# Finer weight and activation loading in the first projection of the first FFN

A Trainium2 kernel in Tile, reviewed for correctness before it was run.

## The reference

~~~python
import math
import jax, jax.numpy as jnp
from jax import lax
import numpy as np
D_MODEL = 2048
BATCH = 1
SEQ = 256
DEPTH = 1
MEM_LEN = 256
D_FF = 5632
POOL_GROUPS = 4
POOL_GROUP_DIM = 128
POOL_WIDTH = POOL_GROUPS * POOL_GROUP_DIM
POOL_WINDOWS = (2, 4, 8, 16)
FOX_HEADS = 16
FOX_HEAD_DIM = 64
FOX_WIDTH = FOX_HEADS * FOX_HEAD_DIM
MEM_HEADS = 4
MEM_HEAD_DIM = 128
MEM_WIDTH = MEM_HEADS * MEM_HEAD_DIM
N_BRANCHES = 3
GATE_WIDTH = N_BRANCHES * D_MODEL
Q_BLOCK = 128
EPS = 1e-6
IN_SPLITS = (POOL_WIDTH, FOX_WIDTH, FOX_WIDTH, FOX_WIDTH, FOX_HEADS, MEM_WIDTH, GATE_WIDTH)
IN_WIDTH = sum(IN_SPLITS)
kernel_name = "hybrid_pool_fox_memxattn_macaron"
def rmsnorm(x, g):
    xf = x.astype(jnp.float32)
    y = xf * lax.rsqrt(jnp.mean(xf * xf, axis=-1, keepdims=True) + EPS)
    return (y * g.astype(jnp.float32)).astype(x.dtype)
def swiglu_half_ffn(x, norm_g, w_gate_up, w_down):
    h = rmsnorm(x, norm_g)
    gate, up = jnp.split(h @ w_gate_up, 2, axis=-1)
    return 0.5 * ((jax.nn.silu(gate) * up) @ w_down)
def causal_window_mean(u, w):
    S = u.shape[1]
    cs = jnp.cumsum(u.astype(jnp.float32), axis=1)
    lagged = jnp.pad(cs, ((0, 0), (w, 0), (0, 0)))[:, :S]
    count = jnp.minimum(jnp.arange(1, S + 1), w).astype(jnp.float32)
    return ((cs - lagged) / count[None, :, None]).astype(u.dtype)
def pool_mixer(u, pool_w, pool_scale):
    B, S, _ = u.shape
    groups = u.reshape(B, S, POOL_GROUPS, POOL_GROUP_DIM)
    pooled = jnp.stack([causal_window_mean(groups[:, :, g], POOL_WINDOWS[g])
                        for g in range(POOL_GROUPS)], axis=2)
    mixed = jnp.einsum('bsgc,gcd->bsgd', pooled - groups, pool_w)
    return mixed.reshape(B, S, POOL_WIDTH) * pool_scale
def forgetting_attention(q, k, v, log_f):
    B, S, H, Dh = q.shape
    c = jnp.cumsum(log_f, axis=1).transpose(0, 2, 1)
    scale = Dh ** -0.5
    outs = []
    for i in range(S // Q_BLOCK):
        q0, q1 = i * Q_BLOCK, (i + 1) * Q_BLOCK
        logits = jnp.einsum('bqhd,bkhd->bhqk', q[:, q0:q1], k[:, :q1]).astype(jnp.float32) * scale
        logits = logits + c[:, :, q0:q1, None] - c[:, :, None, :q1]
        causal = (q0 + jnp.arange(Q_BLOCK))[:, None] >= jnp.arange(q1)[None, :]
        logits = jnp.where(causal[None, None], logits, -jnp.inf)
        p = jax.nn.softmax(logits, axis=-1).astype(v.dtype)
        outs.append(jnp.einsum('bhqk,bkhd->bqhd', p, v[:, :q1]))
    return jnp.concatenate(outs, axis=1)
def memory_attention(q, k, v):
    scale = q.shape[-1] ** -0.5
    logits = jnp.einsum('bshd,bmhd->bhsm', q, k).astype(jnp.float32) * scale
    p = jax.nn.softmax(logits, axis=-1).astype(v.dtype)
    return jnp.einsum('bhsm,bmhd->bshd', p, v)
def setup_inputs(seed: int = 0) -> dict:
    key = jax.random.key(seed)
    ks = jax.random.split(key, 24)
    nrm = lambda k, shape, fan_in: jax.random.normal(k, shape, jnp.float32) * fan_in ** -0.5
    gain = lambda k, shape: 1.0 + 0.1 * jax.random.normal(k, shape, jnp.float32)
    L = DEPTH
    return {
        "x": jax.random.normal(ks[0], (BATCH, SEQ, D_MODEL), jnp.float32),
        "mem": jax.random.normal(ks[1], (BATCH, MEM_LEN, D_MODEL), jnp.float32),
        "ffn1_norm": gain(ks[2], (L, D_MODEL)),
        "ffn1_w_gate_up": nrm(ks[3], (L, D_MODEL, 2 * D_FF), D_MODEL),
        "ffn1_w_down": nrm(ks[4], (L, D_FF, D_MODEL), D_FF),
        "mix_norm": gain(ks[5], (L, D_MODEL)),
        "mem_norm": gain(ks[6], (L, D_MODEL)),
        "w_in": nrm(ks[7], (L, D_MODEL, IN_WIDTH), D_MODEL),
        "b_forget": 2.0 + 0.1 * jax.random.normal(ks[8], (L, FOX_HEADS), jnp.float32),
        "pool_w": nrm(ks[9], (L, POOL_GROUPS, POOL_GROUP_DIM, POOL_GROUP_DIM), POOL_GROUP_DIM),
        "pool_scale": gain(ks[10], (L, POOL_WIDTH)),
        "w_pool_up": nrm(ks[11], (L, POOL_WIDTH, D_MODEL), POOL_WIDTH),
        "fox_q_norm": gain(ks[12], (L, FOX_HEAD_DIM)),
        "fox_k_norm": gain(ks[13], (L, FOX_HEAD_DIM)),
        "w_fox_o": nrm(ks[14], (L, FOX_WIDTH, D_MODEL), FOX_WIDTH),
        "w_mem_kv": nrm(ks[15], (L, D_MODEL, 2 * MEM_WIDTH), D_MODEL),
        "mem_q_norm": gain(ks[16], (L, MEM_HEAD_DIM)),
        "mem_k_norm": gain(ks[17], (L, MEM_HEAD_DIM)),
        "w_mem_o": nrm(ks[18], (L, MEM_WIDTH, D_MODEL), MEM_WIDTH),
        "w_out": nrm(ks[19], (L, D_MODEL, D_MODEL), D_MODEL),
        "ffn2_norm": gain(ks[20], (L, D_MODEL)),
        "ffn2_w_gate_up": nrm(ks[21], (L, D_MODEL, 2 * D_FF), D_MODEL),
        "ffn2_w_down": nrm(ks[22], (L, D_FF, D_MODEL), D_FF),
    }
def reference(x, mem, ffn1_norm, ffn1_w_gate_up, ffn1_w_down, mix_norm, mem_norm, w_in,
              b_forget, pool_w, pool_scale, w_pool_up, fox_q_norm, fox_k_norm, w_fox_o,
              w_mem_kv, mem_q_norm, mem_k_norm, w_mem_o, w_out,
              ffn2_norm, ffn2_w_gate_up, ffn2_w_down):
    B, S, _ = x.shape
    M = mem.shape[1]
    split_idx = list(np.cumsum(IN_SPLITS)[:-1])
    for l in range(DEPTH):
        x = x + swiglu_half_ffn(x, ffn1_norm[l], ffn1_w_gate_up[l], ffn1_w_down[l])
        h = rmsnorm(x, mix_norm[l])
        u_pool, q_f, k_f, v_f, f_logit, q_m, gate_logit = jnp.split(h @ w_in[l], split_idx, axis=-1)
        y_pool = pool_mixer(u_pool, pool_w[l], pool_scale[l]) @ w_pool_up[l]
        q_f = rmsnorm(q_f.reshape(B, S, FOX_HEADS, FOX_HEAD_DIM), fox_q_norm[l])
        k_f = rmsnorm(k_f.reshape(B, S, FOX_HEADS, FOX_HEAD_DIM), fox_k_norm[l])
        v_f = v_f.reshape(B, S, FOX_HEADS, FOX_HEAD_DIM)
        log_f = jax.nn.log_sigmoid(f_logit.astype(jnp.float32) + b_forget[l].astype(jnp.float32))
        y_fox = forgetting_attention(q_f, k_f, v_f, log_f).reshape(B, S, FOX_WIDTH) @ w_fox_o[l]
        k_m, v_m = jnp.split(rmsnorm(mem, mem_norm[l]) @ w_mem_kv[l], 2, axis=-1)
        q_m = rmsnorm(q_m.reshape(B, S, MEM_HEADS, MEM_HEAD_DIM), mem_q_norm[l])
        k_m = rmsnorm(k_m.reshape(B, M, MEM_HEADS, MEM_HEAD_DIM), mem_k_norm[l])
        v_m = v_m.reshape(B, M, MEM_HEADS, MEM_HEAD_DIM)
        y_mem = memory_attention(q_m, k_m, v_m).reshape(B, S, MEM_WIDTH) @ w_mem_o[l]
        g_pool, g_fox, g_mem = jnp.split(jax.nn.sigmoid(gate_logit), N_BRANCHES, axis=-1)
        merged = g_pool * y_pool + g_fox * y_fox + g_mem * y_mem
        x = x + merged @ w_out[l]
        x = x + swiglu_half_ffn(x, ffn2_norm[l], ffn2_w_gate_up[l], ffn2_w_down[l])
    return x
_drawn_inputs = setup_inputs
def setup_inputs(seed=0):
    import zlib
    import numpy as np
    out = dict(_drawn_inputs(seed))
    spreads = {}
    factors = {'mem_norm': 7.967,
     'b_forget': 44.968,
     'fox_q_norm': 4.115,
     'fox_k_norm': 3.579,
     'mem_q_norm': 8.0,
     'mem_k_norm': 8.0,
     'pool_scale': 5.07,
     'ffn2_norm': 5.899}
    for name, (base, spread) in spreads.items():
        noise = np.random.default_rng([zlib.crc32(name.encode()), seed]).standard_normal(out[name].shape)
        drawn = base * np.exp(spread * noise) if base else spread * noise
        out[name] = __import__('jax').numpy.asarray(drawn.astype(out[name].dtype))
    for name, factor in factors.items():
        out[name] = (out[name] * factor).astype(out[name].dtype)
    return out
~~~

## The kernel before

This version passed the check below.

~~~python
from collections import deque
from contextlib import ExitStack
import concourse.bass as bass
import concourse.tile as tile
from concourse import mybir
from concourse._compat import with_exitstack
from concourse.masks import make_identity
F32 = mybir.dt.float32
F32R = mybir.dt.float32r
I32 = mybir.dt.int32
AF = mybir.ActivationFunctionType
ALU = mybir.AluOpType
AX = mybir.AxisListType
P = 128
T = 2
S = 256
D = 2048
KD = D // P
FF = 5632
NFC = FF // 512
DOWN = (2, 5, 8, 11, 14)
MIXED = (3, 0, 4, 1, 5, 2, 6, 7)
KF = FF // P
EPS = 1e-6
WINDOWS = (2, 4, 8, 16)
MASKED = -1e30
MAGIC = float(0x5F3759DF)
@with_exitstack
def hybrid_layer(
    ctx: ExitStack,
    tc: tile.TileContext,
    x,
    mem,
    ffn1_norm,
    ffn1_w_gate_up,
    ffn1_w_down,
    mix_norm,
    mem_norm,
    w_in,
    b_forget,
    pool_w,
    pool_scale,
    w_pool_up,
    fox_q_norm,
    fox_k_norm,
    w_fox_o,
    w_mem_kv,
    mem_q_norm,
    mem_k_norm,
    w_mem_o,
    w_out,
    ffn2_norm,
    ffn2_w_gate_up,
    ffn2_w_down,
    out,
):
    nc = tc.nc
    PSUM = bass.MemoryType.PSUM
    cp = ctx.enter_context(tc.tile_pool(name="cp", bufs=1))
    pp = ctx.enter_context(tc.tile_pool(name="pg", bufs=30))
    wp = ctx.enter_context(tc.tile_pool(name="wp", bufs=3))
    tp = ctx.enter_context(tc.tile_pool(name="tp", bufs=8))
    st = ctx.enter_context(tc.tile_pool(name="st", bufs=2))
    mp = ctx.enter_context(tc.tile_pool(name="mp", bufs=8, space=PSUM))
    dp = ctx.enter_context(tc.tile_pool(name="dp", bufs=1, space=bass.MemoryType.DRAM))
    side = deque()
    pause = [lambda: None]
    def tick():
        if side:
            side.popleft()()
    def drain():
        while side:
            tick()
    def page(shape, dtype, name):
        return pp.tile([P, *shape], dtype, tag="p", name=name)
    def pages(n, shape, dtype, name):
        return [page(shape, dtype, name) for _ in range(n)]
    def bank(name):
        return mp.tile([P, 512], F32, tag="m", name=name)
    def temp(shape, name, dtype=F32):
        return tp.tile([P, *shape], dtype, tag="t", name=name)
    def aux(shape, name):
        return mp.tile([P, *shape], F32, tag="m", name=name)
    xv = x[0].rearrange("(t p) d -> p t d", p=P)
    xc = pages(4, [T, 512], F32, "xc")
    def load_x(c0, n):
        tc.keep_in_program_order(
            nc.sync.dma_start(out=xc[c0 // 512][:, :, c0 % 512 : c0 % 512 + n], in_=xv[:, :, c0 : c0 + n])
        )
    load_x(0, 256)
    rows0 = cp.tile([16, P], F32, name="rows0")
    nc.scalar.dma_start(out=rows0, in_=ffn1_norm[0].rearrange("(k p) -> k p", p=P))
    warm = temp([512], "warm")
    nc.gpsimd.memset(warm, 0.0)
    act = st.tile([P, 1], F32, tag="act", name="act", bufs=1)
    nc.scalar.activation(act, warm[:, :1], AF.Silu)
    pwarm = aux([512], "pwarm")
    for _ in range(2):
        nc.tensor.matmul(pwarm, warm[:, :P], warm, start=True, stop=True)
    ident = cp.tile([P, P], F32, name="ident")
    make_identity(nc, ident)
    cols0 = cp.tile([P, 16], F32, name="cols0")
    pcols0 = aux([16], "pcols0")
    nc.tensor.transpose(pcols0, rows0, ident[:16, :16])
    nc.vector.tensor_copy(cols0, pcols0)
    tri = cp.tile([P, S], F32, name="tri")
    nc.gpsimd.memset(tri, 1.0)
    nc.gpsimd.affine_select(
        out=tri, in_=tri, pattern=[[1, S]], compare_op=ALU.is_ge, fill=0.0, base=0, channel_multiplier=-1
    )
    mask = cp.tile([P, P], F32, name="mask")
    nc.gpsimd.memset(mask, 0.0)
    nc.gpsimd.affine_select(
        out=mask, in_=mask, pattern=[[-1, P]], compare_op=ALU.is_ge, fill=MASKED, base=0, channel_multiplier=1
    )
    inv = cp.tile([P, 16], F32, name="inv")
    nc.gpsimd.iota(
        inv, pattern=[[1, 16]], base=1, channel_multiplier=0, allow_small_or_imprecise_dtypes=True
    )
    cols = cp.tile([P, 56], F32, name="cols")
    bforget = cp.tile([P, 16], F32, name="bforget")
    rows = cp.tile([56, P], F32, name="rows")
    def small_loads():
        nc.vector.reciprocal(inv, inv)
        for i, g in enumerate((mix_norm, mem_norm, ffn2_norm)):
            nc.scalar.dma_start(out=rows[16 * i : 16 * i + 16, :], in_=g[0].rearrange("(k p) -> k p", p=P))
        nc.scalar.dma_start(out=rows[48:52, :], in_=pool_scale[0].rearrange("(k p) -> k p", p=P))
        for i, g in enumerate((fox_q_norm, fox_k_norm)):
            for r in range(2):
                nc.scalar.dma_start(out=rows[52 + i : 53 + i, 64 * r : 64 * r + 64], in_=g)
        for i, g in enumerate((mem_q_norm, mem_k_norm)):
            nc.scalar.dma_start(out=rows[54 + i : 55 + i, :], in_=g)
        nc.scalar.dma_start(out=bforget, in_=b_forget[0].partition_broadcast(P))
    def small_cols():
        pcols = aux([56], "pcols")
        nc.tensor.transpose(pcols, rows, ident[:56, :56])
        nc.vector.tensor_copy(cols, pcols)
    G_FFN1 = cols0
    G_MIX, G_MEM, G_FFN2 = (cols[:, 16 * i : 16 * i + 16] for i in range(3))
    G_POOL = cols[:, 48:52]
    G_FQ, G_FK, G_MQ, G_MK = (cols[:, 52 + i : 53 + i] for i in range(4))
    def rsqrt(ss, n, scale, name):
        v = st.tile([P, n], F32, tag=f"v{n}", name=name + "v")
        nc.vector.tensor_scalar(v, ss, scale, EPS, ALU.mult, ALU.add)
        y = st.tile([P, n], F32, tag=f"y{n}", name=name + "y", bufs=3)
        a = st.tile([P, n], F32, tag=f"a{n}", name=name + "a")
        ai = a.bitcast(I32)
        nc.vector.tensor_scalar(ai, v.bitcast(I32), 1, None, ALU.logical_shift_right)
        nc.vector.tensor_scalar(y.bitcast(I32), ai, -1.0, MAGIC, ALU.mult, ALU.add)
        for _ in range(3):
            nc.vector.tensor_tensor(a, y, y, ALU.mult)
            nc.vector.scalar_tensor_tensor(a, a, -0.5, v, ALU.mult, ALU.mult)
            nc.vector.scalar_tensor_tensor(y, a, 1.5, y, ALU.add, ALU.mult)
        return y
    def split(dst, j0, nj, src, gain=None):
        h, lo = dst[:, j0 : j0 + nj, 0, :], dst[:, j0 : j0 + nj, 1, :]
        if gain is None:
            nc.scalar.activation(h, src, AF.Copy)
            nc.vector.tensor_tensor(lo, src, h.bitcast(F32), ALU.subtract)
        else:
            nc.scalar.activation(h, src, AF.Copy, scale=gain)
            nc.vector.scalar_tensor_tensor(lo, src, gain, h.bitcast(F32), ALU.mult, ALU.subtract)
    def to_lhs_part(tiles, jj, src, gains, name):
        dst = page([2, 2, S], F32R, name)
        tiles.append(dst)
        ps = aux([2, S], name)
        for j in range(2):
            for t in range(T):
                k = 2 * jj + j
                nc.tensor.transpose(ps[:, j, t * P : (t + 1) * P], src(t)[:, k * P : (k + 1) * P], ident)
        if gains is None or isinstance(gains, float):
            split(dst, 0, 2, ps, gains)
        else:
            for j in range(2):
                k = 2 * jj + j
                split(dst, j, 1, ps[:, j : j + 1, :], gains[:, k : k + 1])
    def to_lhs(tiles, src, gains, name):
        return [lambda jj=jj: to_lhs_part(tiles, jj, src, gains, name) for jj in range(2)]
    def lhs_of(tiles):
        return lambda k, part, t: tiles[k // 2][:, k % 2, part, t * P : (t + 1) * P]
    def form_page(forms, tiles, j):
        xp = tiles[j]
        v, f = temp([2, S], "fv"), temp([4, P], "ff")
        nc.vector.tensor_tensor(v, xp[:, :, 0, :].bitcast(F32), xp[:, :, 1, :].bitcast(F32), ALU.add)
        a12, a22, a11, a21 = (v[:, kk, t * P : (t + 1) * P] for kk in range(2) for t in range(T))
        nc.vector.tensor_tensor(f[:, 0, :], a21, a22, ALU.subtract)
        nc.vector.tensor_tensor(f[:, 1, :], f[:, 0, :], a11, ALU.subtract)
        nc.vector.tensor_tensor(f[:, 2, :], a11, a21, ALU.subtract)
        nc.vector.tensor_tensor(f[:, 3, :], f[:, 1, :], a12, ALU.add)
        dst = page([2, 4, P], F32R, "form")
        nc.scalar.activation(dst[:, 0, :, :], f, AF.Copy)
        nc.vector.tensor_tensor(dst[:, 1, :, :], f, dst[:, 0, :, :].bitcast(F32), ALU.subtract)
        forms[j] = dst
    def parts(n):
        return (
            wp.tile([P, n], F32R, tag="wh", name="wh", bufs=5),
            wp.tile([P, n], F32R, tag="wl", name="wl", bufs=5),
        )
    def cut(dst, src):
        nc.scalar.activation(dst[0], src, AF.Copy)
        nc.vector.tensor_tensor(dst[1], src, dst[0].bitcast(F32), ALU.subtract)
    def add_product(ps, sides, wt, col, start, stop):
        for q, (part, i) in enumerate(((0, 0), (1, 0), (0, 1))):
            nc.tensor.matmul(
                ps, sides[part], wt[i][:, col : col + 512], start=start and q == 0, stop=stop and q == 2
            )
    def pair_group(w, c0, c1, lhs, forms, order, seven=None, hook=None):
        seven = list(forms) if seven is None else seven
        at = [i for i, u in enumerate(order) if u in seven]
        acc, terms = {}, {}
        def into(key, last):
            if key not in acc:
                acc[key] = bank("mm")
                return acc[key], True, last
            return acc[key], False, last
        for i, u in enumerate(order):
            end = i == len(order) - 1
            if hook:
                hook(i, u)
            raw = wp.tile([P, 2, 2, 512], F32, tag="raw", name="raw")
            for n, cc in enumerate((c0, c1)):
                nc.sync.dma_start(
                    out=raw[:, n, :, :],
                    in_=w[2 * u * P : (2 * u + 2) * P, cc : cc + 512].rearrange("(k p) c -> p k c", p=P),
                )
            if u not in seven:
                for n in range(2):
                    wt = parts(1024)
                    cut(wt, raw[:, n, :, :].rearrange("p k c -> p (k c)"))
                    for t in range(T):
                        for kk in range(2):
                            ps, start, stop = into((t, n), end and kk == 1)
                            add_product(ps, [lhs(2 * u + kk, q, t) for q in range(2)], wt, kk * 512, start, stop)
                    if not at or i > at[-1] or 1 < i < at[0]:
                        tick()
                continue
            last = i == at[-1]
            s = raw.rearrange("p n k c -> p (n k) c")
            plain = parts(1024)
            cut(plain, s[:, 0:2, :].rearrange("p s c -> p (s c)"))
            ta, tb = page([2, 512], F32, "ta"), page([2, 512], F32, "tb")
            nc.vector.tensor_tensor(ta, s[:, 3:4, :].to_broadcast([P, 2, 512]), s[:, 1:3, :], ALU.add)
            ha = (page([1024], F32R, "hah"), page([1024], F32R, "hal"))
            cut(ha, ta.rearrange("p s c -> p (s c)"))
            plain2 = parts(512)
            cut(plain2, s[:, 2, :])
            nc.vector.tensor_tensor(tb[:, 0, :], ta[:, 0, :], s[:, 2, :], ALU.add)
            nc.vector.tensor_tensor(tb[:, 1, :], tb[:, 0, :], s[:, 0, :], ALU.add)
            hb = (page([1024], F32R, "hbh"), page([1024], F32R, "hbl"))
            cut(hb, tb.rearrange("p s c -> p (s c)"))
            fm = lambda m: [forms[u][:, q, m, :] for q in range(2)]
            xq = lambda kk, t: [lhs(2 * u + kk, q, t) for q in range(2)]
            for key, sides, wt, col in (
                ("p1", xq(1, 0), plain, 512),
                ((0, 0), xq(0, 0), plain, 0),
                ("p5", fm(0), ha, 0),
                ("p7", fm(2), ha, 512),
                ((0, 1), fm(3), plain2, 0),
                ("p6", fm(1), hb, 0),
                ((1, 0), xq(0, 1), hb, 512),
            ):
                ps, start, stop = into(key, last if isinstance(key, str) else end)
                add_product(ps, sides, wt, col, start, stop)
            if last:
                a, u3, u4, v = (temp([512], n) for n in ("ua", "u3", "u4", "uv"))
                nc.scalar.activation(a, acc["p1"], AF.Copy)
                nc.vector.tensor_tensor(u3, acc["p6"], a, ALU.add)
                nc.vector.tensor_tensor(u4, acc["p5"], u3, ALU.subtract)
                nc.vector.tensor_tensor(u3, acc["p7"], u3, ALU.add)
                nc.vector.tensor_tensor(v, acc["p5"], u3, ALU.subtract)
                terms = {(0, 0): a, (1, 0): u3, (0, 1): u4, (1, 1): v}
        return acc, terms
    def mm_group(w, c0, kt, lhs, cols=((0, 512),), before=None):
        ncol = sum(n for _, n in cols)
        per, half = 2048 // ncol, 1024 // ncol
        ps = [[bank("mm") for _ in cols] for _ in range(T)]
        cuts = [0, 1, 2, *range(4, kt + 1, per)] if before else [*range(0, kt, per), kt]
        for k0, k1 in zip(cuts, cuts[1:]):
            nk = k1 - k0
            raw = wp.tile([P, per, ncol], F32, tag="raw", name="raw")
            load = nc.sync.dma_start(
                out=raw[:, :nk, :],
                in_=w[k0 * P : (k0 + nk) * P, c0 : c0 + ncol].rearrange("(k p) c -> p k c", p=P),
            )
            if before:
                tc.keep_in_program_order(load)
            if before:
                before(k0)
            for h0 in range(0, nk, half):
                nh = min(half, nk - h0)
                wh, wl = (b.rearrange("p (k c) -> p k c", c=ncol) for b in parts(half * ncol))
                rv, hv, lv = raw[:, h0 : h0 + nh, :], wh[:, :nh, :], wl[:, :nh, :]
                nc.scalar.activation(hv, rv, AF.Copy)
                nc.vector.tensor_tensor(lv, rv, hv.bitcast(F32), ALU.subtract)
                for t in range(T):
                    for kk in range(nh):
                        k = k0 + h0 + kk
                        for i, (o, n) in enumerate(cols):
                            for q, (part, wt) in enumerate(((0, wh), (0, wl), (1, wh))):
                                nc.tensor.matmul(
                                    ps[t][i][:, :n],
                                    lhs(k, part, t),
                                    wt[:, kk, o : o + n],
                                    start=k == 0 and q == 0,
                                    stop=k == kt - 1 and q == 2,
                                )
                tick()
        return ps
    def sumsq(ss, t, c, src):
        junk = temp([512], "junk")
        return nc.scalar.activation(junk, src, AF.Square, accum_out=ss[:, t, c : c + 1])
    def row_rstd(ss, name):
        r = st.tile([P, T], F32, tag="rr", name=name + "r")
        nc.vector.tensor_reduce(r, ss, axis=AX.X, op=ALU.add)
        return rsqrt(r, T, 1.0 / D, name)
    def sums(acc, terms, n):
        return [[acc[t, n]] + ([terms[t, n]] if terms else []) for t in range(T)]
    class Stream:
        def __init__(self, views):
            self.views, self.cur = views, {}
        def load(self, c):
            self.cur[c] = page([T, 512], F32, "xr")
            nc.sync.dma_start(out=self.cur[c], in_=self.views[c])
        def added(self, c, ps):
            xr = self.cur.pop(c)
            for t in range(T):
                for one in ps[t]:
                    nc.vector.tensor_tensor(xr[:, t, :], one, xr[:, t, :], ALU.add)
            return xr
    def residual(old, gains, name):
        ss = st.tile([P, T, 4], F32, tag="ss", name=name + "ss")
        kept = dp.tile([4, P, T * 512], F32, name=name + "d")
        tiles, rs = [], []
        def cb(c, ps):
            xr = old.added(c, ps)
            side.extend(to_lhs(tiles, lambda t: xr[:, t, :], gains[:, 4 * c : 4 * c + 4], name))
            for t in range(T):
                sumsq(ss, t, c, xr[:, t, :])
            nc.sync.dma_start(out=kept[c], in_=xr.rearrange("p t n -> p (t n)"))
            if c == 3:
                rs.append(row_rstd(ss, name))
        return cb, tiles, rs, Stream([kept[c].rearrange("p (t n) -> p t n", t=T) for c in range(4)])
    def form_steps(forms, tiles, n=3):
        return [lambda j=j: form_page(forms, tiles, j) for j in range(n)]
    def ffn(lx, forms, rs, wgu, wd, stream, cb, before=None):
        hid, flat = [], {}
        hdram = dp.tile([NFC - 1, P, 4 * S], F32, tag="hd", name="hd", bufs=2)
        rh = st.tile([P, T], F32, tag="rh", name="rh")
        def put(c, hd):
            dst = []
            def turn(jj):
                if jj == 0:
                    dst.append(page([4, S], F32, "hf"))
                ps = aux([2, S], "hid")
                for j in range(2):
                    for t in range(T):
                        k = 2 * jj + j
                        nc.tensor.transpose(ps[:, j, t * P : (t + 1) * P], hd[t][:, k * P : (k + 1) * P], ident)
                nc.scalar.activation(dst[0][:, 2 * jj : 2 * jj + 2, :], ps, AF.Copy)
                if jj == 1:
                    nc.sync.dma_start(out=hdram[c], in_=dst[0].rearrange("p k s -> p (k s)"))
            return [lambda: turn(0), lambda: turn(1)]
        def get(c):
            if c < NFC - 1:
                flat[c] = page([4, S], F32, "hg")
                nc.sync.dma_start(out=flat[c].rearrange("p k s -> p (k s)"), in_=hdram[c])
        def use(c):
            if c < NFC - 1:
                f = flat.pop(c)
                for jj in range(2):
                    hid.append(page([2, 2, S], F32R, "hid"))
                    split(hid[-1], 0, 2, f[:, 2 * jj : 2 * jj + 2, :])
        def gated(c, gate, up):
            hd = []
            for t in range(T):
                s = gate[t]
                if c == 0:
                    s = temp([512], "sg")
                nc.scalar.activation(s, gate[t], AF.Silu, scale=rs[0][:, t : t + 1])
                h = temp([512], "hd") if c == 0 else up[t]
                nc.vector.scalar_tensor_tensor(h, up[t], rh[:, t : t + 1], s, ALU.mult, ALU.mult)
                hd.append(h)
            return hd
        pa = mm_group(wgu, 0, KD, lx, before=before)
        nc.vector.tensor_scalar(rh, rs[0], 0.5, None, ALU.mult)
        pb = mm_group(wgu, FF, KD, lx)
        hd = gated(0, [pa[t][0] for t in range(T)], [pb[t][0] for t in range(T)])
        side.extend(put(0, hd))
        for c in range(1, NFC):
            if c == NFC - 1:
                side.extend(put_last)
            acc, terms = pair_group(wgu, c * 512, FF + c * 512, lx, forms, MIXED)
            for n in range(2):
                for t in range(T):
                    d = terms[t, n]
                    nc.vector.tensor_tensor(d, acc[t, n], d, ALU.add)
            hd = gated(c, [terms[t, 0] for t in range(T)], [terms[t, 1] for t in range(T)])
            if c < NFC - 1:
                side.extend(put(c, hd))
            if c == NFC - 2:
                put_last = [lambda: get(0), lambda: get(1)]
        drain()
        use(0)
        last = to_lhs(hid, lambda t: hd[t], None, "hid")
        down = {}
        def first_block(i, u):
            if u % 2 == 0:
                c = u // 2
                if c + 2 < NFC - 1:
                    get(c + 2)
                if c + 1 < NFC - 1:
                    use(c + 1)
                elif c + 1 == NFC - 1:
                    for f in last:
                        f()
            if u + 1 in DOWN:
                form_page(down, hid, u + 1)
            if i == 17:
                stream.load(0)
                stream.load(1)
        def second_block(i, u):
            if i == 17:
                stream.load(2)
                stream.load(3)
        lh = lhs_of(hid)
        ps, terms = pair_group(wd, 0, 512, lh, down, range(KF // 2), DOWN, first_block)
        side.extend(pause * 6)
        for n in range(2):
            cb(n, sums(ps, terms, n))
        rest = [u for u in range(15) if u not in DOWN]
        order = [*range(15, 22), rest[0], *(u for both in zip(DOWN, rest[1:6]) for u in both), *rest[6:]]
        ps, terms = pair_group(wd, 1024, 1536, lh, down, order, DOWN, second_block)
        side.extend(pause * 2)
        for n in range(2):
            cb(2 + n, sums(ps, terms, n))
    ss0 = st.tile([P, T, 4], F32, tag="ss", name="ss0")
    tiles0, rs0 = [], []
    def prepare(c, jj):
        to_lhs_part(tiles0, jj, lambda t: xc[c][:, t, :], G_FFN1[:, 4 * c : 4 * c + 4], "x0")
    def before(k0):
        if k0 == 0:
            load_x(256, 256)
            prepare(0, 0)
        elif k0 == 1:
            load_x(512, 512)
        elif k0 == 4:
            load_x(1024, 512)
        elif k0 == 8:
            load_x(1536, 512)
    def row_sums(cs):
        for c in cs:
            for t in range(T):
                tc.keep_in_program_order(sumsq(ss0, t, c, xc[c][:, t, :]))
    side.append(lambda: prepare(0, 1))
    side.extend(pause)
    for c in range(1, 4):
        side.append(lambda c=c: prepare(c, 0))
        side.append(lambda c=c: prepare(c, 1))
    side.append(lambda: row_sums(range(4)) or rs0.append(row_rstd(ss0, "x0")))
    forms0 = {}
    side.extend(form_steps(forms0, tiles0))
    side.append(small_loads)
    side.extend(pause * 3 + [small_cols])
    s0 = Stream([xv[:, :, c * 512 : (c + 1) * 512] for c in range(4)])
    cb, x1, rs, s1 = residual(s0, G_MIX, "x1")
    lx = lhs_of(x1)
    ffn(lhs_of(tiles0), forms0, rs0, ffn1_w_gate_up[0], ffn1_w_down[0], s0, cb, before=before)
    def head_norm(buf, nh, name):
        width = buf[0].shape[1]
        hd = width // nh
        hs = st.tile([P, T, nh], F32, tag=f"hs{nh}", name=name + "hs")
        for t in range(T):
            for c in range(width // 512):
                cs = slice(c * 512, (c + 1) * 512)
                n = 512 // hd
                sq = temp([n, hd], "sq")
                nc.scalar.activation(sq, buf[t][:, cs].rearrange("p (h d) -> p h d", d=hd), AF.Square)
                nc.vector.tensor_reduce(hs[:, t, c * n : (c + 1) * n], sq, axis=AX.X, op=ALU.add)
        r = rsqrt(hs.rearrange("p t h -> p (t h)"), T * nh, 1.0 / hd, name)
        for t in range(T):
            b3 = buf[t].rearrange("p (h d) -> p h d", d=hd)
            rb = r[:, t * nh : (t + 1) * nh].unsqueeze(2).to_broadcast([P, nh, hd])
            nc.vector.tensor_tensor(b3, b3, rb, ALU.mult)
    def head_T(dst, buf, gain, scale, name):
        def step(jj):
            ps = aux([2, S], name)
            for j in range(2):
                for t in range(T):
                    k = 2 * jj + j
                    nc.tensor.transpose(ps[:, j, t * P : (t + 1) * P], buf[t][:, k * P : (k + 1) * P], ident)
            o = 2 * (jj % 2)
            nc.vector.tensor_scalar(dst[jj // 2][:, o : o + 2, :], ps, gain, scale, ALU.mult, ALU.mult)
        return [lambda jj=jj: step(jj) for jj in range(2 * len(dst))]
    def project(w, c0, ncol, lhs, r, name, forms=None):
        if ncol == 512:
            both = page([T, ncol], F32, name)
            buf = [both[:, t, :] for t in range(T)]
        else:
            buf = pages(T, [ncol], F32, name)
        if forms:
            acc, terms = pair_group(w, c0, c0 + 512, lhs, forms, MIXED)
            for g in range(2):
                for t in range(T):
                    d = terms[t, g]
                    nc.vector.tensor_tensor(d, acc[t, g], d, ALU.add)
                    nc.scalar.activation(
                        buf[t][:, g * 512 : (g + 1) * 512], d, AF.Copy, scale=r[0][:, t : t + 1]
                    )
            return buf
        for g in range(ncol // 512):
            ps = mm_group(w, c0 + g * 512, KD, lhs)
            for t in range(T):
                nc.scalar.activation(
                    buf[t][:, g * 512 : (g + 1) * 512], ps[t][0], AF.Copy, scale=r[0][:, t : t + 1]
                )
        return buf
    win = w_in[0]
    mraw, mt, rm = [], [], []
    ssm = st.tile([P, T, 4], F32, tag="ss", name="ssm")
    def load_mem():
        for t in range(T):
            mraw.append(pages(2, [2, 512], F32, "mraw"))
            for i in range(2):
                nc.sync.dma_start(
                    out=mraw[t][i],
                    in_=mem[0, t * P : (t + 1) * P, i * 1024 : (i + 1) * 1024].rearrange("p (c n) -> p c n", n=512),
                )
    forms1 = {}
    side.extend(form_steps(forms1, x1))
    side.append(load_mem)
    side.extend(pause)
    for c in range(4):
        side.extend(to_lhs(mt, lambda t, c=c: mraw[t][c // 2][:, c % 2, :], G_MEM[:, 4 * c : 4 * c + 4], "memT"))
        side.append(lambda c=c: [sumsq(ssm, t, c, mraw[t][c // 2][:, c % 2, :]) for t in range(T)])
    side.append(lambda: rm.append(row_rstd(ssm, "rm")))
    qf = project(win, 512, 1024, lx, rs, "qf")
    head_norm(qf, 16, "qf")
    qT = pages(2, [4, S], F32, "qT")
    side.extend(pause * 2 + head_T(qT, qf, G_FQ, 0.125, "qT"))
    kf = project(win, 1536, 1024, lx, rs, "kf", forms1)
    drain()
    head_norm(kf, 16, "kf")
    kT = pages(2, [4, S], F32, "kT")
    side.extend(pause * 2 + head_T(kT, kf, G_FK, 1.0, "kT"))
    lm = lhs_of(mt)
    km = project(w_mem_kv[0], 0, 512, lm, rm, "km")
    head_norm(km, 4, "km")
    mkT = page([4, S], F32, "mkT")
    side.extend(pause * 4 + head_T([mkT], km, G_MK, 1.0, "mkT"))
    ps = mm_group(win, 3584, KD, lx, cols=((0, 264), (264, 264)))
    z = st.tile([P, T, 16], F32, tag="z", name="z", bufs=1)
    qm2 = page([T, 512], F32, "qm")
    qm = [qm2[:, t, :] for t in range(T)]
    for t in range(T):
        r = rs[0][:, t : t + 1]
        nc.vector.scalar_tensor_tensor(z[:, t, :], ps[t][0][:, :16], r, bforget, ALU.mult, ALU.add)
        nc.scalar.activation(qm[t][:, :248], ps[t][0][:, 16:264], AF.Copy, scale=r)
        nc.scalar.activation(qm[t][:, 248:], ps[t][1][:, :264], AF.Copy, scale=r)
    e = st.tile([P, T, 16], F32, tag="e", name="e", bufs=1)
    nc.vector.scalar_tensor_tensor(e, z, -1.0, z, ALU.mult, ALU.max)
    nc.scalar.activation(e, e, AF.Exp, scale=-1.0)
    u = st.tile([P, T, 16], F32, tag="u", name="u", bufs=1)
    lf = st.tile([P, T, 16], F32, tag="lf", name="lf", bufs=1)
    nc.vector.tensor_scalar(u, e, 1.0, None, ALU.add)
    nc.scalar.activation(lf, u, AF.Ln)
    nc.vector.scalar_tensor_tensor(e, u, -1.0, e, ALU.add, ALU.subtract)
    nc.vector.reciprocal(u, u)
    nc.vector.tensor_tensor(e, e, u, ALU.mult)
    nc.vector.tensor_tensor(e, lf, e, ALU.subtract)
    nc.vector.scalar_tensor_tensor(lf, z, 0.0, e, ALU.min, ALU.subtract)
    head_norm(qm, 4, "qm")
    cd = dp.tile([16, S], F32, name="cd")
    cq = st.tile([P, T, 16], F32, tag="cq", name="cq", bufs=1)
    cb2 = []
    def cumulate():
        pc = aux([S], "pc")
        nc.tensor.matmul(pc[:16, :P], lf[:, 0, :], tri[:, :P], start=True, stop=True)
        nc.tensor.matmul(pc[:16, P:], lf[:, 0, :], tri[:, P:], start=True, stop=False)
        nc.tensor.matmul(pc[:16, P:], lf[:, 1, :], tri[:, :P], start=False, stop=True)
        ncT = st.tile([16, S], F32, tag="ncT", name="ncT", bufs=1)
        nc.vector.tensor_scalar(ncT, pc[:16, :], -1.0, None, ALU.mult)
        nc.sync.dma_start(out=cd, in_=ncT)
        pq = aux([T, 16], "pq")
        nc.tensor.matmul(pq[:, 0, :], tri[:, :P], lf[:, 0, :], start=True, stop=True)
        nc.tensor.matmul(pq[:, 1, :], tri[:, P:], lf[:, 0, :], start=True, stop=False)
        nc.tensor.matmul(pq[:, 1, :], tri[:, :P], lf[:, 1, :], start=False, stop=True)
        nc.vector.tensor_copy(cq, pq)
    def spread():
        for i in range(4):
            cb2.append(page([4, S], F32, "cb"))
            nc.sync.dma_start(out=cb2[i], in_=cd[4 * i : 4 * i + 4, :].partition_broadcast(P))
    mqT = page([4, S], F32, "mqT")
    side.extend(pause * 2 + [cumulate])
    side.extend(head_T([mqT], qm, G_MQ, 1.0, "mqT"))
    side.append(spread)
    vm = project(w_mem_kv[0], 512, 512, lm, rm, "vm")
    drain()
    def staged(n, steps, gap):
        first, *rest = steps
        side.append(lambda: first(0))
        side.extend(pause)
        for i in range(n):
            if i + 1 < n:
                side.append(lambda i=i: first(i + 1))
            for f in rest:
                side.append(lambda f=f, i=i: f(i))
            side.extend(pause * gap)
    ym = pages(2, [2, 2, S], F32R, "ym")
    msc = 128.0**-0.5
    mpr, mpt = {}, {}
    def mem_logits(h):
        lg = aux([T, S], "mlg")
        for t in range(T):
            nc.tensor.matmul(lg[:, t, :], mqT[:, h, t * P : (t + 1) * P], mkT[:, h, :], start=True, stop=True)
        nm = st.tile([P, T], F32, tag="nm", name="nm")
        nc.vector.tensor_reduce(nm, lg, axis=AX.X, op=ALU.max, negate=True)
        nc.vector.tensor_scalar(nm, nm, msc, None, ALU.mult)
        rsum = st.tile([P, T], F32, tag="rsum", name="rsum")
        pr = mpr[h] = temp([T, S], "mpr")
        for t in range(T):
            nc.scalar.activation(
                pr[:, t, :], lg[:, t, :], AF.Exp, bias=nm[:, t : t + 1], scale=msc, accum_out=rsum[:, t : t + 1]
            )
        nc.vector.reciprocal(rsum, rsum)
        for t in range(T):
            nc.vector.tensor_scalar(pr[:, t, :], pr[:, t, :], rsum[:, t : t + 1], None, ALU.mult)
    def mem_turn(h):
        pr = mpr.pop(h)
        pt = aux([T, S], "mpt")
        for m in range(2):
            for t in range(T):
                nc.tensor.transpose(pt[:, m, t * P : (t + 1) * P], pr[:, t, m * P : (m + 1) * P], ident)
        mpt[h] = temp([T, S], "mptc")
        nc.scalar.copy(mpt[h], pt)
    def mem_values(h):
        ptc = mpt.pop(h)
        av = aux([S], "mav")
        for m in range(2):
            nc.tensor.matmul(av, vm[m][:, h * P : (h + 1) * P], ptc[:, m, :], start=m == 0, stop=m == 1)
        split(ym[h // 2], h % 2, 1, av.unsqueeze(1))
    side.extend(pause)
    staged(4, (mem_logits, mem_turn, mem_values), 0)
    ps = mm_group(win, 0, KD, lx)
    yp = pages(2, [2, 2, S], F32R, "yp")
    poolw = temp([4, P], "poolw")
    nc.sync.dma_start(out=poolw, in_=pool_w[0].rearrange("g c d -> c g d"))
    uf = []
    for t in range(T):
        u = temp([512], "uf")
        nc.scalar.activation(u, ps[t][0], AF.Copy, scale=rs[0][:, t : t + 1])
        uf.append(u)
    pooled = {}
    def pool_window(g):
        w = WINDOWS[g]
        pu = aux([S], "pu")
        for t in range(T):
            nc.tensor.transpose(pu[:, t * P : (t + 1) * P], uf[t][:, g * P : (g + 1) * P], ident)
        ua, sa, sb = (temp([16 + S], "pool") for _ in range(3))
        for b in (ua, sa, sb):
            nc.gpsimd.memset(b[:, :16], 0.0)
        nc.scalar.copy(ua[:, 16:], pu)
        cur, nxt, step = ua, sa, 1
        while step < w:
            nc.vector.tensor_tensor(nxt[:, 16:], cur[:, 16:], cur[:, 16 - step : 16 + S - step], ALU.add)
            cur, nxt = nxt, (sb if nxt is sa else sa)
            step *= 2
        nc.vector.scalar_tensor_tensor(
            nxt[:, 16 + w :], cur[:, 16 + w :], 1.0 / w, ua[:, 16 + w :], ALU.mult, ALU.subtract
        )
        nc.vector.tensor_tensor(nxt[:, 16 : 16 + w], cur[:, 16 : 16 + w], inv[:, :w], ALU.mult)
        nc.vector.tensor_tensor(nxt[:, 16 : 16 + w], nxt[:, 16 : 16 + w], ua[:, 16 : 16 + w], ALU.subtract)
        pooled[g] = nxt
    def pool_mix(g):
        pm = aux([S], "pm")
        nc.tensor.matmul(pm, poolw[:, g, :], pooled.pop(g)[:, 16:], start=True, stop=True)
        split(yp[g // 2], g % 2, 1, pm.unsqueeze(1), G_POOL[:, g : g + 1])
    side.append(lambda: pool_window(0))
    for g in range(4):
        if g < 3:
            side.append(lambda g=g: pool_window(g + 1))
        else:
            side.extend(pause)
        side.append(lambda g=g: pool_mix(g))
    vf = project(win, 2560, 1024, lx, rs, "vf")
    drain()
    yf = pages(4, [2, 2, S], F32R, "yf")
    fpr, fpt = {}, {}
    def fox_logits(pair):
        fpr[pair] = []
        lgs = [aux([3 * P], "flg") for _ in range(2)]
        halves = [(lg, slice(64 * i, 64 * i + 64)) for i, lg in enumerate(lgs)]
        for lg, hs in halves:
            nc.tensor.matmul(lg[:, :P], qT[pair // 4][hs, pair % 4, :P], kT[pair // 4][hs, pair % 4, :P], start=True, stop=True)
        for lg, hs in halves:
            nc.tensor.matmul(lg[:, P:], qT[pair // 4][hs, pair % 4, P:], kT[pair // 4][hs, pair % 4, :], start=True, stop=True)
        for i, lg in enumerate(lgs):
            h = 2 * pair + i
            ck = cb2[h // 4][:, h % 4, :]
            pr = temp([3 * P], "fpr")
            nc.vector.scalar_tensor_tensor(pr[:, :P], lg[:, :P], cq[:, 0, h : h + 1], ck[:, :P], ALU.add, ALU.add)
            nc.vector.scalar_tensor_tensor(pr[:, P:], lg[:, P:], cq[:, 1, h : h + 1], ck, ALU.add, ALU.add)
            diag = pr.rearrange("p (b k) -> p b k", k=P)[:, 0:3:2, :]
            nc.vector.tensor_tensor(diag, diag, mask.unsqueeze(1).to_broadcast([P, 2, P]), ALU.add)
            nm = st.tile([P, T], F32, tag="nm", name="nm")
            rsum = st.tile([P, T], F32, tag="rsum", name="rsum")
            parts = (pr[:, :P], pr[:, P:])
            for t in range(T):
                nc.vector.tensor_reduce(nm[:, t : t + 1], parts[t], axis=AX.X, op=ALU.max, negate=True)
            for t in range(T):
                nc.scalar.activation(
                    parts[t], parts[t], AF.Exp, bias=nm[:, t : t + 1], accum_out=rsum[:, t : t + 1]
                )
            nc.vector.reciprocal(rsum, rsum)
            for t in range(T):
                nc.vector.tensor_scalar(parts[t], parts[t], rsum[:, t : t + 1], None, ALU.mult)
            fpr[pair].append(pr)
    def fox_turn(pair):
        fpt[pair] = []
        for pr in fpr.pop(pair):
            pt = aux([3 * P], "fpt")
            for i in range(3):
                nc.tensor.transpose(pt[:, i * P : (i + 1) * P], pr[:, i * P : (i + 1) * P], ident)
            ptc = temp([3 * P], "fptc")
            nc.scalar.copy(ptc, pt)
            fpt[pair].append(ptc)
    def fox_values(pair):
        av = aux([S], "fav")
        for i, ptc in enumerate(fpt.pop(pair)):
            h = 2 * pair + i
            hs, vs = slice(64 * i, 64 * i + 64), slice(h * 64, h * 64 + 64)
            nc.tensor.matmul(av[hs, :P], vf[0][:, vs], ptc[:, :P], start=True, stop=True)
            nc.tensor.matmul(av[hs, P:], vf[0][:, vs], ptc[:, P : 2 * P], start=True, stop=False)
            nc.tensor.matmul(av[hs, P:], vf[1][:, vs], ptc[:, 2 * P :], start=False, stop=True)
        split(yf[pair // 2], pair % 2, 1, av.unsqueeze(1))
    staged(8, (fox_logits, fox_turn, fox_values), 0)
    acc = pages(4, [T, 512], F32, "acc")
    mg = []
    branches = (
        (w_pool_up[0], 4, lhs_of(yp), 0),
        (w_mem_o[0], 4, lhs_of(ym), 2 * D),
        (w_fox_o[0], 8, lhs_of(yf), D),
    )
    for i, (w, kt, ly, off) in enumerate(branches):
        if i == 2:
            drain()
        for c0 in range(0, 4, 2):
            gates = {}
            def sigmoid(c, src):
                gates[c] = []
                for t in range(T):
                    g = src[t] if i == 2 else temp([512], "gate")
                    nc.scalar.activation(g, src[t], AF.Sigmoid, scale=rs[0][:, t : t + 1])
                    gates[c].append(g)
            def merge(c):
                py = mm_group(w, c * 512, kt, ly)
                for t in range(T):
                    a, g = acc[c][:, t, :], gates[c][t]
                    if i == 0:
                        nc.vector.tensor_tensor(a, py[t][0], g, ALU.mult)
                    else:
                        nc.vector.tensor_tensor(g, py[t][0], g, ALU.mult)
                        nc.vector.tensor_tensor(a, a, g, ALU.add)
                if i == 2:
                    side.extend(to_lhs(mg, lambda t, c=c: acc[c][:, t, :], None, "mg"))
            if i == 2:
                o = 4112 + off + c0 * 512
                pg, terms = pair_group(win, o, o + 512, lx, forms1, MIXED)
                for n in range(2):
                    for t in range(T):
                        d = terms[t, n]
                        nc.vector.tensor_tensor(d, pg[t, n], d, ALU.add)
                for n in range(2):
                    sigmoid(c0 + n, [terms[t, n] for t in range(T)])
                for n in range(2):
                    merge(c0 + n)
            else:
                for c in (c0, c0 + 1):
                    pg = mm_group(win, 4112 + off + c * 512, KD, lx)
                    sigmoid(c, [pg[t][0] for t in range(T)])
                    merge(c)
    cb, x2, rs, s2 = residual(s1, G_FFN2, "x2")
    lg = lhs_of(mg)
    formsg, forms2 = {}, {}
    side.extend(form_steps(formsg, mg))
    for c in range(2):
        s1.load(c)
        ps = mm_group(w_out[0], c * 512, KD, lg)
        cb(c, [[ps[t][0]] for t in range(T)])
    for c in range(2, 4):
        s1.load(c)
    po, terms = pair_group(w_out[0], 1024, 1536, lg, formsg, MIXED)
    side.extend(pause * 2)
    for n in range(2):
        cb(2 + n, sums(po, terms, n))
    side.extend(form_steps(forms2, x2))
    def store(c, ps):
        o = s2.added(c, ps)
        for t in range(T):
            nc.sync.dma_start(out=out[0, t * P : (t + 1) * P, c * 512 : (c + 1) * 512], in_=o[:, t, :])
    ffn(lhs_of(x2), forms2, rs, ffn2_w_gate_up[0], ffn2_w_down[0], s2, store)
_INS = [
    "x", "mem", "ffn1_norm", "ffn1_w_gate_up", "ffn1_w_down", "mix_norm", "mem_norm", "w_in", "b_forget",
    "pool_w", "pool_scale", "w_pool_up", "fox_q_norm", "fox_k_norm", "w_fox_o", "w_mem_kv", "mem_q_norm",
    "mem_k_norm", "w_mem_o", "w_out", "ffn2_norm", "ffn2_w_gate_up", "ffn2_w_down",
]
_OUTS = [((1, 256, 2048), "float32")]
def kernel(**inputs):
    import numpy as _np
    import concourse.bacc as _bacc
    import concourse.tile as _tile
    from concourse import mybir as _mybir
    from concourse.bass_utils import run_bass_kernel_spmd as _run
    nc = _bacc.Bacc("TRN2", target_bir_lowering=False, num_devices=1)
    arrays, args = {}, []
    for name in _INS:
        a = _np.ascontiguousarray(inputs[name])
        arrays[f"in_{name}_dram"] = a
        args.append(nc.dram_tensor(f"in_{name}_dram", a.shape, _mybir.dt.from_np(a.dtype), kind="ExternalInput").ap())
    for i, (shape, dtype) in enumerate(_OUTS):
        dt = _mybir.dt.from_np(_np.dtype(dtype))
        args.append(nc.dram_tensor(f"out_{i}_dram", shape, dt, kind="ExternalOutput").ap())
    with _tile.TileContext(nc, schedule_with_timeline_sim=True) as tc:
        hybrid_layer(tc, *args)
    r = _run(nc, [arrays], core_ids=[0])
    got = tuple(r.results[0][f"out_{i}_dram"] for i in range(len(_OUTS)))
    return got[0]
~~~

## The change

The first matmul group of the kernel is cut into smaller weight loads (1, 1, 1, 1, 2, 2, 4 and 4 K-tiles), so that the tensor engine can start on the first weights sooner. Up to four K-tiles' worth of small loads now share one staging tile, so the finer cuts take no extra slots from the `raw` tag. The loads of `x` are placed later between the weight loads, each just before its data is needed. The queue of side steps gets a pause at the front so that the transposes still follow their loads.

~~~diff
--- before.py
+++ after.py
@@ -273,14 +273,16 @@
     def mm_group(w, c0, kt, lhs, cols=((0, 512),), before=None):
         ncol = sum(n for _, n in cols)
         per, half = 2048 // ncol, 1024 // ncol
         ps = [[bank("mm") for _ in cols] for _ in range(T)]
-        cuts = [0, 1, 2, *range(4, kt + 1, per)] if before else [*range(0, kt, per), kt]
+        cuts = [0, 1, 2, 3, 4, 6, *range(8, kt + 1, per)] if before else [*range(0, kt, per), kt]
         for k0, k1 in zip(cuts, cuts[1:]):
             nk = k1 - k0
-            raw = wp.tile([P, per, ncol], F32, tag="raw", name="raw")
+            if k0 % per == 0:
+                whole = wp.tile([P, per, ncol], F32, tag="raw", name="raw")
+            raw = whole[:, k0 % per : k0 % per + nk, :]
             load = nc.sync.dma_start(
-                out=raw[:, :nk, :],
+                out=raw,
                 in_=w[k0 * P : (k0 + nk) * P, c0 : c0 + ncol].rearrange("(k p) c -> p k c", p=P),
             )
             if before:
                 tc.keep_in_program_order(load)
@@ -438,22 +440,22 @@
     def prepare(c, jj):
         to_lhs_part(tiles0, jj, lambda t: xc[c][:, t, :], G_FFN1[:, 4 * c : 4 * c + 4], "x0")
     def before(k0):
         if k0 == 0:
-            load_x(256, 256)
             prepare(0, 0)
         elif k0 == 1:
+            load_x(256, 256)
+        elif k0 == 3:
             load_x(512, 512)
-        elif k0 == 4:
+        elif k0 == 6:
             load_x(1024, 512)
         elif k0 == 8:
             load_x(1536, 512)
     def row_sums(cs):
         for c in cs:
             for t in range(T):
                 tc.keep_in_program_order(sumsq(ss0, t, c, xc[c][:, t, :]))
-    side.append(lambda: prepare(0, 1))
-    side.extend(pause)
+    side.extend(pause + [lambda: prepare(0, 1)] + pause)
     for c in range(1, 4):
         side.append(lambda c=c: prepare(c, 0))
         side.append(lambda c=c: prepare(c, 1))
     side.append(lambda: row_sums(range(4)) or rs0.append(row_rstd(ss0, "x0")))
~~~

## The check

The check is the build for the chip, then a run in the instruction-level simulator with its race detector on. The run must end, and the outputs must be finite and agree with the reference within bounds. The ways it can end:

A. it passes
B. a data race: two accesses to the same memory (SBUF, PSUM or DRAM) that nothing orders, a PSUM bank conflict among them
C. a semaphore race: a wait that different increments can meet, or an increment or clear that is not ordered with a wait and can change what the wait sees
D. deadlock or hang: instructions wait on each other for ever, whether the build finds the cycle, the simulator stops, or the run times out
E. NaN or inf turns up in an output or on the way
F. wrong values: finite, but they differ from the reference by more than the check allows
G. a read of memory that was never written or still holds another tile's data, or an access out of bounds
H. the build refuses the kernel: no space, an operand or instruction that the hardware rules do not allow, or a check of the builder such as low-precision accumulation
I. the chip stops the program with an error

## The review, before the run

Only the `mm_group` call with `before=before` takes new cuts. There `ncol` = 512, `per` = 4, `half` = 2 and `kt` = 16.

**Cuts.** The list is 0, 1, 2, 3, 4, 6, 8, 12, 16, so all 16 K-tiles are covered once and in order. `whole` is created at k0 = 0, 4, 8 and 12. Its slices are 0:1, 1:2, 2:3 and 3:4, then 0:2 and 2:4, then 0:4 twice. None crosses the four-row tile, and each slice that is read was written by its own DMA.

**Other callers.** With `ncol` 512 every k0 is a multiple of 4. With `cols=((0, 264), (264, 264))`, `per` = 3 and k0 = 0, 3, 6, 9, 12, 15, so `whole` is always fresh; the last slice is 0:1. No stale `whole` is reached.

**Side steps against matmuls.** This is the place that deserves the least trust. `tiles[k // 2]` must exist when a matmul is emitted, and each `prepare` must follow its `load_x` in program order. There is one tick per half chunk, 10 in all:
- k0=0: `prepare(0, 0)` gives tile 0 from columns 0:256, loaded at the top. Matmul k=0. Tick 1: pause.
- k0=1: `load_x(256, 256)`. Matmul k=1 uses tile 0. Tick 2: `prepare(0, 1)` gives tile 1.
- k0=2: matmul k=2 uses tile 1. Tick 3: pause.
- k0=3: `load_x(512, 512)`. Matmul k=3 uses tile 1. Tick 4: `prepare(1, 0)` gives tile 2.
- k0=4: k=4,5 use tile 2. Tick 5 gives tile 3, also from `xc[1]`.
- k0=6: `load_x(1024, 512)`. k=6,7 use tile 3. Tick 6 gives tile 4 from `xc[2]`.
- k0=8: `load_x(1536, 512)`. k=8,9 use tile 4, tick 7 gives tile 5, k=10,11 use it, and tick 8 gives tile 6 from `xc[3]`.
- k0=12: k=12,13 use tile 6, tick 9 gives tile 7, k=14,15 use it. Tick 10 runs `row_sums` and appends to `rs0`.

The next line, `nc.vector.tensor_scalar(rh, rs[0], ...)`, finds `rs0` filled by exactly the last tick. The old version used 9 ticks for 9 entries; the new one uses 10 for 10. The queue left for the second group is therefore the same as before: three form steps, `small_loads`, three pauses and `small_cols` in its 8 ticks.

**Slots and deadlock.** The tag `raw` has 3 buffers. The group now needs 4 tiles instead of 6. Only the tile of k0=12 waits, for the cuts of k=0..3. Those need loads that are all earlier in the kept order on `nc.sync`; `load_x(1536, 512)` also stands before it. `wh` and `wl` are used 10 times over 5 buffers, and the sixth use waits for the matmuls of k=0, which need only the first 256 columns. No cycle.

**Races.** DMAs write disjoint rows of one `whole` while ScalarE and VectorE read earlier rows. Tile tracks the accesses and releases the slot after all accessors. `xc[0]` was already loaded in two parts this way in the version that passed.

**PSUM.** The two accumulators keep their own banks. Transposes go to other `aux` banks of the 8. `start=k == 0 and q == 0` and the stop flag fire once per accumulator, and k still rises, so sums are taken in the same order and the numbers do not change.

**Pages.** At most 4 `xc` and 8 `tiles0` pages are live here against 30 slots. Their first-write order is consistent with the trace above.

**Shapes.** Slicing `raw` again, `raw[:, h0 : h0 + nh, :]`, is a slice of a slice, which `src(t)[:, ...]` already does on `xr[:, t, :]`. The DMA shapes match on both sides, [128, nk, 512]. SBUF use is unchanged, since the tile shape and tag are the same.

Chances: A 95%, B 1%, C 0.5%, D 1.5%, E 0.3%, F 0.6%, G 0.6%, H 0.4%, I 0.1%.

Forecast: A.

## The result

The version passed the check. It also gave the right result on a Trainium2 chip.

## An earlier try

An earlier version of this change produced NaN or inf:

~~~text
NonfiniteError: x0_141 has 32768 nan elements, 100%
~~~

From that version to this one:

~~~diff
--- before.py
+++ after.py
@@ -454,8 +454,7 @@
         for c in cs:
             for t in range(T):
                 tc.keep_in_program_order(sumsq(ss0, t, c, xc[c][:, t, :]))
-    side.append(lambda: prepare(0, 1))
-    side.extend(pause)
+    side.extend(pause + [lambda: prepare(0, 1)] + pause)
     for c in range(1, 4):
         side.append(lambda c=c: prepare(c, 0))
         side.append(lambda c=c: prepare(c, 1))
~~~

## Which parts matter

Each of these was run through the same check:

- the change without its part at lines 277 to 282 (from `cuts = [0, 1, 2, *range(4, kt + 1, per)] if before else [*range(0, kt,`) of the kernel before: was refused by the build ("IndexError: list index out of range /   line 467, in hybrid_layer: ffn(lhs_of(tiles0), forms0, rs0, ffn1_w_gate_up[0], ffn1_w_down[0], s0, cb, before=before) /   line 384, in ffn: pa = mm_group(wgu, 0, KD, lx, before=before)")
- the change without its part at lines 442 to 446 (from `load_x(256, 256)`) of the kernel before: passed the check
- the change without its part at lines 454 to 455 (from `side.append(lambda: prepare(0, 1))`) of the kernel before: produced NaN or inf ("NonfiniteError: x0_141 has 32768 nan elements, 100%")

## Why

The change moves weight loads, `x` loads and side steps against each other. What keeps it right is that the three schedules still line up. In each trip `mm_group` emits the weight load, then `before(k0)`, then for each half chunk the cuts, the matmuls and one `tick()`.

**The window for each step.** A `prepare` must come after its `load_x` in emission order, because Tile takes dependencies from the order of accesses. It must also come before the matmul that evaluates `tiles[k // 2]`. The new cuts give ten ticks, and the queue holds ten entries up to and including `row_sums`.
- `prepare(0, 1)` is tick 2, in trip k0=1. Its load is emitted in that trip's `before(1)`, and k=2 uses tile 1 in the next trip.
- `prepare(1, 0)` is tick 4, in trip k0=3. Its load is in `before(3)`, and k=4 uses tile 2 in the next trip.
- `prepare(2, 0)` is tick 6, in trip k0=6. Its load is in `before(6)`, and k=8 uses tile 4 in the next trip.

None of these three can move by a tick in either direction. `prepare(3, 0)` is tick 8. It could run one tick earlier but not later, since k=12 needs tile 6.

**One tick too early.** The earlier try lacked only the leading pause, and the run without the part at lines 454 to 455 gives the same error. There `prepare(0, 1)` is tick 1, in trip k0=0, before `load_x(256, 256)` is emitted in trip k0=1. The transposes then read columns that nothing has written, and the simulator fills such memory with NaN.

The message "x0_141 has 32768 nan elements, 100%" fits. 32768 is 128 × 256, the size of the slice `ps[:, j : j + 1, :]` that one `split` call reads with a column gain. By the same count, tick 3 would read `xc[1]` before `before(3)`, and tick 5 `xc[2]` before `before(6)`. The message does not show those two.

**One tick too late.** Without the new cuts, the old list 0, 1, 2, 4, 8, 12, 16 meets the new pauses. Ticks 1 to 3 are then pause, `prepare(0, 1)`, pause, so only tiles 0 and 1 exist when k=4 asks for tile 2. That is the "IndexError: list index out of range" from the build. The old list also has no k0 of 3 or 6, so two `x` loads would never be emitted, but the build stops first.

**The later `x` loads.** Without them the kernel passes. The old places emit every load in the same trip or an earlier one, so the windows only widen. These lines set timing and are not needed for a right result. The extra pause is what makes the later loads legal.

**The shared staging tile.** `whole` is renewed at k0 = 0, 4, 8 and 12, and no slice crosses four rows. A cut from 3 to 6 would have run past its end (not run). For the 264-column group, `per` is 3 and every k0 is a multiple of 3, so each load gets a new tile. The `raw` tag has three buffers. In the first group only the fourth tile waits, and its holder, the tile of k0=0, is read by cuts emitted earlier.

**Values.** k still rises from 0 to 15 in each accumulator, with `start=k == 0 and q == 0`, so the sums keep their order.

**Not settled.** No run shows whether the change is faster. No run tests the new cuts with the old queue and the old load places (not run). Nor do the runs show whether accesses to `whole` are tracked by slice or by tile.

## On a chip

This version also gave the right result on a Trainium2 chip, which the result states. With several small loads in flight at once, their landing needs care: the Trainium skill's page "DMA: Bandwidth & Descriptors" says that a wait on a semaphore shared by two DMAs in flight can pass before the first has fully landed. Whether the loads here share semaphores is not shown. The check counts a wait that different increments can meet as a failure (C), and this version passed it.

## The review in hindsight

The forecast was right. The step that decided it was the list under "Side steps against matmuls", which sets each tick beside the `before(k0)` of its trip and the tile its matmuls ask for. It closed both sides of the window: "each `prepare` must follow its `load_x` in program order", and the tile must exist when the matmul is emitted. Two of the three runs with a part left out failed, on exactly these two sides, one with NaN and one with the IndexError. The check that ten ticks serve ten entries, so that `rs[0]` is filled by the last one, was correct too.

One thing could have been added. The list shows three steps with no slack in either direction, but the review does not say so. It therefore does not say that one pause more or less would break the kernel, nor that the moved `x` loads are the reason for the extra pause.

## What to carry to other kernels

When work is taken from a queue once per loop pass (here once per half chunk), a change to the number of passes can move the queued steps. List each step with the pass that emits its load and the pass that first uses its result, and check both sides. In this kernel one tick early read memory that was never written and gave NaN, and a queue too slow for the old cuts indexed a tile that did not exist. Cuts, loads and pauses that depend on each other have to be checked together.
